# A change to a kernel

A Trainium2 kernel in raw Bass. Each change is traced through the code before it is run; then its result is given, and at the end why.

## The inputs

From the reference program:

~~~python
D_MODEL = 2048
BATCH = 1
SEQ = 256
DEPTH = 2
D_MIX = D_MODEL
N_GROUPS = 4
GROUP_W = D_MIX // N_GROUPS
HEAD_DIM = 128
N_HEADS = GROUP_W // HEAD_DIM
DIFF_QK_DIM = HEAD_DIM // 2
MOBA_BLOCK = 256
MOBA_TOPK = 3
MOBA_Q_CHUNK = 64
GLA_DK = HEAD_DIM // 2
GLA_DV = HEAD_DIM
GLA_RANK = 16
GLA_TAU = 16.0
GLA_CHUNK = 64
Q_BLOCK = 128
ROPE_THETA = 500000.0
ROPE_FRACTION = 4
RMS_EPS = 1e-6
FOX_F_BIAS_CENTER = 3.0
SEGMENTS = (
    ("fox_q", GROUP_W), ("fox_k", GROUP_W), ("fox_v", GROUP_W),
    ("fox_f", N_HEADS), ("fox_g", GROUP_W),
    ("diff_q", GROUP_W), ("diff_k", GROUP_W), ("diff_v", GROUP_W), ("diff_g", GROUP_W),
    ("moba_q", GROUP_W), ("moba_k", GROUP_W), ("moba_v", GROUP_W), ("moba_g", GROUP_W),
    ("gla_q", N_HEADS * GLA_DK), ("gla_k", N_HEADS * GLA_DK), ("gla_v", N_HEADS * GLA_DV),
    ("gla_a", GLA_RANK), ("gla_g", GROUP_W),
)
D_IN = sum(w for _, w in SEGMENTS)
DEPTH_2 = 1
CTX_LEN = 256
GRID_W = 64
A_HEAD = 64
def setup_inputs(seed=0):
    out = dict(first_inputs(seed))
    for name, value in second_inputs(seed + 1).items():
        if name != "x":
            out[name + "_2"] = value
    return out
def setup_inputs(seed=0):
    import zlib
    import numpy as np
    out = dict(_drawn_inputs(seed))
    spreads = {}
    factors = {'fox_fb': 52.304,
     'diff_norm_g': 8.0,
     'gla_ba': 3.149,
     'gla_norm_g': 6.823,
     'final_norm_g': 2.768,
     'ctx_2': 3.105,
     'c_ctx_2': 5.013,
     'rwkv_w_up_2': 8.0,
     'rwkv_a0_2': 2.951,
     'rwkv_a_up_2': 3.345,
     'rwkv_k_k_2': 64.0,
     'rwkv_k_a_2': 31.842,
     'rwkv_ln_w_2': 17.936,
     'rwkv_ln_b_2': 64.0,
     'gdn_a_log_2': 2.833,
     'gdn_norm_w_2': 16.785,
     'norm2_w_2': 3.283}
    for name, (base, spread) in spreads.items():
        noise = np.random.default_rng([zlib.crc32(name.encode()), seed]).standard_normal(out[name].shape)
        drawn = base * np.exp(spread * noise) if base else spread * noise
        out[name] = jnp.asarray(drawn.astype(out[name].dtype))
    for name, factor in factors.items():
        out[name] = (out[name] * factor).astype(out[name].dtype)
    return out
~~~

## The kernel

This version passes the check below. Parts that the changes do not touch are left out, as marked.

~~~python
import concourse.bass as bass
from concourse import mybir
from contextlib import ExitStack
import math
import numpy as np
F32 = mybir.dt.float32
FR = mybir.dt.float32r
U8 = mybir.dt.uint8
ALU = mybir.AluOpType
ACT = mybir.ActivationFunctionType
AX = mybir.AxisListType
mult, add, sub = ALU.mult, ALU.add, ALU.subtract
# ... lines 13 to 29 left out
CST = {}
# ... lines 31 to 41 stand in the diff
    c = np.zeros((128, CSTN), np.float32)
    def put(name, v):
        o, w = CST[name]
        c[:, o:o + w] = v
    put("ident", a == b)
# ... lines 47 to 56 left out
    for nm, rot, width, pn in (("d", 16, 64, "permd"), ("m", 32, 128, "permm")):
# ... lines 58 to 60 left out
        C = np.ones((128, 256), np.float32)
        S = np.zeros((128, 256), np.float32)
# ... lines 63 to 74 left out
    put("scan", sc[None, :])
    ty = np.zeros((128, 6))
# ... lines 77 to 79 left out
        ty[:, 4 + q] = i % 2 == q
# ... lines 81 to 105 stand in the diff
        self.n, self.at, self.known, self.sems = {}, {}, known, sems
    def mark(self, sem, *event):
        step = 16 if sem.startswith("dma_") else 1
        self.n[sem] = self.n.get(sem, 0) + step
        if event:
            self.at[event] = (sem, self.n[sem])
        return (self.sems[sem] if self.sems else sem, step)
    def done(self, *event):
        return self.known[event] if self.known is not None else None
    def last(self, sem):
        return (sem, self.n[sem]) if self.n.get(sem) else None
class Waits:
    def __init__(self, e, counts):
        self.e, self.counts, self.seen = e, counts, {}
    def wait_ge(self, point):
        if point is None:
            return
        sem, value = point
        if self.counts.sems is not None and self.seen.get(sem, 0) < value:
            self.e.wait_ge(self.counts.sems[sem], value)
            self.seen[sem] = value
class Count:
    def then_inc(self, sem, step):
        return self
# ... lines 130 to 133 left out
class Ring:
    def __init__(self, name, bufs):
        self.name, self.bufs, self.n = name, bufs, 0
    def take(self):
        u = self.n
        self.n += 1
        return self.bufs[u % len(self.bufs)], u
    def before(self, u):
        return ("free", self.name, u - len(self.bufs))
class Weave:
    def __init__(self):
        self.said = set()
    def run(self, *streams, behind=None):
        left = list(streams)
# ... lines 148 to 156 left out
def together(*streams):
    left = list(streams)
# ... lines 159 to 179 left out
def program(nc, W, WSM, LORA, PARd, CSTd, MSKd, CTX, XIN, XS, OUT):
    ctx = ExitStack()
    with ctx:
# ... lines 183 to 199 left out
        def C(name, i=0, n=None):
            o, m = CST[name]
            return cst[:, o + i:o + i + (m if n is None else n)]
        def M(name, i=0, n=None):
            o, m = MSK[name]
            return msk8[:, o + i:o + i + (m if n is None else n)]
        ident, ones, bones = C("ident"), C("ones"), C("bones")
        def bc(ap, n):
            return ap[:, None, :].broadcast_to([ap.shape[0], n, ap.shape[1]])
# ... lines 209 to 226 left out
            def alloc(m):
                at[0] += m
                assert at[0] <= n, (name, at[0])
                return whole[:, at[0] - m:at[0]]
# ... lines 231 to 268 left out
        B, D, R, G, K, Z = Mem(), Mem(), Mem(), Mem(), Mem(), Mem()
        with ExitStack() as keep:
# ... lines 271 to 274 left out
            with ExitStack() as st:
# ... lines 276 to 302 left out
                R.d = []
# ... lines 304 to 313 stand in the diff
                R.y, R.s = R.z[:, 0:256], R.a[:, 0:256]
# ... lines 315 to 318 left out
                G.Y = {"q": xbuf(256), "k": xbuf(512), "v": xbuf(512), "z": xbuf(256)}
# ... lines 320 to 327 stand in the diff
                G.mring = [alloc(2048) for _ in range(2)]
# ... lines 329 to 360 left out
        counts = Counts()
# ... lines 362 to 371 left out
        def mark(sem, *event):
            return counts.mark(sem, *event)
        def done(*event):
            return counts.done(*event)
        def last(sem):
            return counts.last(sem)
        def free(ring, u):
            return counts.done(*ring.before(u)) if u >= len(ring.bufs) else None
        def ends(engine, stage):
            for sem in counts.n:
                if sem.startswith(engine + "_"):
# ... lines 383 to 393 left out
        def tensor(e):
            w = Waits(e, counts)
            weave = Weave()
            PJ, AT, MD, GL, DR, PB, MB = rings()
            def mm(out, lhsT, rhs, start, stop):
                return e.matmul(out, lhsT, rhs, start=start, stop=stop)
# ... lines 400 to 461 left out
            def spread(ring, tag, sm, n, heads):
# ... lines 463 to 465 left out
                wd = 128 // heads
# ... lines 467 to 585 left out
            def gla(l):
# ... lines 587 to 618 left out
                for h in range(4):
# ... lines 620 to 624 left out
                    hs = slice(128 * h, 128 * h + 128)
# ... lines 626 to 664 left out
            def feed_a():
                for c in range(8):
                    for j, key in enumerate("rkv"):
# ... lines 668 to 705 stand in the diff
# ... lines 706 to 753 left out
            def chain(c, d):
                g, ring = R.d[d], DR[d]
                for i, q in enumerate(ORDER[d]):
# ... lines 757 to 760 left out
                    w.wait_ge(done("AK", c, d))
                    w.wait_ge(done("Vt", c))
                    mm(b[:, 0:128], g.KK[:, s], g.H, True, False)
                    for k in range(2):
                        t = mm(b[:, 64 * k:64 * k + 64], g.AK[:, 512 * k + 128 * q:512 * k + 128 * q + 128],
                               R.Vt[:, q, 64 * k:64 * k + 64], False, k == 1)
# ... lines 767 to 773 stand in the diff
# ... lines 774 to 783 left out
                    if q < 2:
                        b, u = ring.take()
                        w.wait_ge(free(ring, u))
                        w.wait_ge(done("RK", c, d))
                        mm(b[:, 0:128], g.H, g.Rd[:, s], True, False)
                        for k in range(2):
                            o = b[64 * k:64 * k + 64, 0:128]
                            ua = slice(256 * k + 128 * q, 256 * k + 128 * q + 128)
                            mm(o, R.Vt[:, q, 64 * k:64 * k + 64], g.RK[:, ua], False, False)
                            t = mm(o, g.U[:, 64 * k:64 * k + 64], g.RB[:, ua], False, True)
                        t.then_inc(*mark("pe_chain", "cy", c, d, i))
                    yield
# ... lines 796 to 802 stand in the diff
# ... lines 803 to 848 left out
            def whole_b(h, d):
# ... lines 850 to 870 left out
                for q in range(2):
                    s = slice(128 * q, 128 * q + 128)
                    mm(b[:, s], G.kb[:, s], G.qb[:, s], True, True)
                for q in range(2):
# ... lines 875 to 881 stand in the diff
                    w.wait_ge(free(ring, u))
                    w.wait_ge(done("S", h, d, i))
# ... lines 884 to 890 stand in the diff
# ... lines 891 to 895 left out
                    if q < 2:
# ... lines 897 to 899 left out
                        w.wait_ge(done("AT", h, d))
                        mm(b[:, 0:128], g.S, g.qs[:, s], True, False)
                        mm(b[:, 0:128], g.U, g.AT[:, s], False, True).then_inc(*mark("pe_chain", "go", h, d, i))
# ... lines 903 to 993 left out
        def scalar(e):
            w = Waits(e, counts)
            weave = Weave()
            PJ, AT, MD, GL, DR, PB, MB = rings()
            def af(out, a, func, scale=1.0, bias=0.0):
                return e.activation(out, a, func, scale=scale, bias=bias)
            def cp(out, a, scale=1.0):
                return e.activation(out, a, ACT.Copy, scale=scale)
# ... lines 1002 to 1154 left out
            def gla(l):
# ... lines 1156 to 1220 left out
            def small_projections():
# ... lines 1222 to 1235 left out
                for m in range(2):
                    w.wait_ge(done("shift", 2 + m))
                    af(D.sg[:, m, :], D.sg[:, m, :], ACT.Tanh, scale=0.5).then_inc(*mark("act_rwkv", "sgt", m))
            def feed_a():
                for c in range(8):
                    for j, key in enumerate("rkv"):
                        def ev(b, u, key=key, c=c):
                            w.wait_ge(done("mixed", key, c - 1)) if c else w.wait_ge(done("zrfree", 3))
                            cp(D.Z[key][:, 0:b.shape[1]], b).then_inc(*mark("act_rwkv", "free", "pj", u))
                            counts.at[("z", key, c)] = counts.last("act_rwkv")
# ... lines 1246 to 1272 stand in the diff
                w.wait_ge(done("lw", c, d))
                w.wait_ge(done("zfree", c, d))
                w.wait_ge(done("w0h"))
                af(R.z, b, ACT.Tanh, scale=0.5, bias=R.w0h[:, 8 * d + c:8 * d + c + 1]).then_inc(*mark("act_rwkv", "free", ring.name, u))
                counts.at[("zt", c, d)] = counts.last("act_rwkv")
                b, u = ring.take()
                w.wait_ge(done("la", c, d))
                af(R.a, b, ACT.Tanh, scale=0.5, bias=R.a0h[:, 8 * d + c:8 * d + c + 1]).then_inc(*mark("act_rwkv", "free", ring.name, u))
# ... lines 1281 to 1283 left out
                af(g.es[:, 0:4], g.es[:, 0:4], ACT.Exp).then_inc(*mark("act_rwkv", "es", c, d))
# ... lines 1285 to 1312 left out
            def chain(c, d):
                g, ring = R.d[d], DR[d]
                for i, q in enumerate(ORDER[d]):
# ... lines 1316 to 1324 left out
                    if i < 3:
# ... lines 1326 to 1336 left out
                        t.then_inc(*mark("act_rwkv", "free", ring.name, uses))
                        counts.at[("H", c, d, i + 1)] = counts.last("act_rwkv")
                    else:
                        b2, u2 = ring.take()
                        w.wait_ge(done("cy", c, d, i))
                        cp(g.Y[:, s], b2[:, 0:128]).then_inc(*mark("act_rwkv", "free", ring.name, u2))
                        counts.at[("Y", c, d)] = counts.last("act_rwkv")
                    yield
# ... lines 1345 to 1351 stand in the diff
                    yield from weave.until(("z", c))
# ... lines 1353 to 1356 left out
                    af(R.z, R.kkn, ACT.Square).then_inc(*mark("act_rwkv", "sq", ("kk", c)))
# ... lines 1358 to 1360 left out
                    cp(R.Vt, b.rearrange("p (q c) -> p q c", q=4)).then_inc(*mark("act_rwkv", "free", "d1", u))
# ... lines 1362 to 1398 left out
            def whole_b(h, d):
# ... lines 1400 to 1408 left out
                for q in range(4):
                    s = slice(128 * q, 128 * q + 128)
                    t = cp(g.Ke[:, s], G.kt[:, s], G.b["eend"][:, q, col:col + 1])
                t.then_inc(*mark("act_gdn", "Ke", h, d))
# ... lines 1413 to 1415 left out
                w.wait_ge(done("AT", h, d))
# ... lines 1417 to 1423 stand in the diff
                    yield
                    w.wait_ge(done("gu", h, d, i))
                    cp(g.U, b[:, 128:256], G.b["beta"][:, q, col:col + 1]).then_inc(*mark("act_gdn", "free", ring.name, u))
                    counts.at[("gU", h, d, i)] = counts.last("act_gdn")
# ... lines 1428 to 1430 left out
                    if q < 2:
                        b, u = ring.take()
                        w.wait_ge(done("go", h, d, i))
                        cp(g.O[:, s], b[:, 0:128]).then_inc(*mark("act_gdn", "free", ring.name, u))
# ... lines 1435 to 1562 left out
        def vector(e):
            w = Waits(e, counts)
            weave = Weave()
            PJ, AT, MD, GL, DR, PB, MB = rings()
# ... lines 1567 to 1569 left out
            def own(sem):
                w.wait_ge(last(sem))
# ... lines 1572 to 1607 left out
                ts(sm[:, 0:n], b[:, 0:n], c1, c2, mult, add).then_inc(*mark(sem, "free", ring.name, u))
# ... lines 1609 to 1684 left out
            def attend(l):
                V = "dve_layer"
                for i, (g, h) in enumerate(HEADS):
# ... lines 1688 to 1694 left out
                    use = []
# ... lines 1696 to 1756 left out
            def gla(l):
# ... lines 1758 to 1775 left out
                def take_scores(lv):
                    w.wait_ge(done("gsc", l, lv))
                    own(V)
                    mk = M("gla", 128 * (lv if lv >= 0 else 7), 128)
# ... lines 1780 to 1783 left out
                for lv in range(7, -2, -1):
                    if lv < 6:
                        take_scores(lv + 1)
                    if lv >= 0:
                        wd = 1 << lv
# ... lines 1789 to 1846 left out
            e.tensor_copy(L.sc[:, :, 0:2], scv).then_inc(*mark("dve_mod", "msc", "L"))
# ... lines 1848 to 1863 left out
            def shift(n, dst, z, rows, both, sem, *event):
                N = 512 if both else 256
# ... lines 1866 to 1898 left out
            def feed_a():
                for c in range(8):
                    for j, key in enumerate("rkv"):
# ... lines 1902 to 1951 stand in the diff
# ... lines 1952 to 1960 left out
                if d == 0:
                    e.tensor_tensor_scan(cc, C("scan"), z, 0.0, mult, add).then_inc(*mark(V))
                else:
                    e.tensor_tensor_scan(cc[:, ::-1], C("scan"), z[:, ::-1], 0.0, mult, add).then_inc(*mark(V))
# ... lines 1965 to 2008 left out
            def scores(c, d):
# ... lines 2010 to 2013 left out
                for nm, dst in (("NA", g.NA), ("AK", g.AK)):
                    use = [ring.take(), ring.take()]
                    yield
                    w.wait_ge(done("s" + nm, c, d))
                    w.wait_ge(done("rz"))
# ... lines 2019 to 2027 stand in the diff
                for k, (b, u) in enumerate(use):
                    for j, dst in enumerate((g.RB, g.RK)):
                        t = e.copy_predicated(dst[:, 256 * k:256 * k + 256].rearrange("p (u t) -> p u t", u=2), bc(im, 2),
                                              b[:, 256 * j:256 * j + 256].rearrange("p (u t) -> p u t", u=2))
                    t.then_inc(*mark(V, "free", ring.name, u))
                counts.at[("RK", c, d)] = counts.last(V)
            def chain(c, d):
                g, ring = R.d[d], DR[d]
                e.memset(g.H, 0.0).then_inc(*mark("dve_rwkv", "H", c, d, 0))
# ... lines 2037 to 2045 left out
# ... lines 2046 to 2052 stand in the diff
                for c in range(8):
# ... lines 2054 to 2112 left out
            tt(D.mu4, bcl(P("mu"), 6), bc(C("type"), 28), mult).then_inc(*mark(V))
            ts(D.mu1, P("mu"), -1.0, 1.0, mult, add).then_inc(*mark(V))
# ... lines 2115 to 2121 stand in the diff
            weave.run(branch_a(), feed_a())
# ... lines 2123 to 2128 left out
            def whole_b(h, d):
# ... lines 2130 to 2139 left out
                yield
# ... lines 2141 to 2152 stand in the diff
                tt(g.AT, g.dec[:, 0:256], b[:, 0:256], mult).then_inc(*mark(V, "AT", h, d))
                counts.at[("gfree", h + 1, d)] = counts.last(V)
                yield
# ... lines 2156 to 2162 stand in the diff
                    b, u = ring.take()
# ... lines 2164 to 2179 left out
            def branch_b():
                V = "dve_gdn"
                for h in range(8):
                    yield from weave.until(("y", h))
                    for key, dst, n in (("q", G.qb, h), ("k", G.kb, 8 + h), ("v", G.vb, 16 + h)):
                        weave.said.add(("yfree", key, h))
                        N = 256 if key == "q" else 512
                        zv = G.Y[key].rearrange("p (s t) -> p s t", t=256)
                        wd = G.t1[:, 0:N]
# ... lines 2189 to 2235 left out
            def modulation_b():
                for n in range(8, 24):
                    for g in range(4):
# ... lines 2239 to 2243 left out
                        if g == 0:
                            w.wait_ge(done("modsum", n - 1))
                            e.tensor_copy(G.macc, b).then_inc(*mark("dve_mod", "free", "mb", u))
                        else:
                            own("dve_mod")
                            tt(G.macc, G.macc, b, add).then_inc(*mark("dve_mod", "free", "mb", u))
                    counts.at[("macc", n)] = counts.last("dve_mod")
# ... lines 2251 to 2253 left out
                    modded(b, u, n, "mb")
# ... lines 2255 to 2260 stand in the diff
            w.wait_ge(done("gln"))
# ... lines 2262 to 2264 left out
            stt(G.b["g"], G.b["g"], -1.0, bc(G.ea, 4), mult, mult).then_inc(*mark(V, "g"))
# ... lines 2266 to 2351 left out
        def gpsimd(e):
# ... lines 2353 to 2392 left out
                    e.tensor_tensor(r, r, C("C" + g[0]), mult).then_inc(*mark("pool_layer", "ropec", l, n))
# ... lines 2394 to 2409 left out
            def gla(l):
# ... lines 2411 to 2451 left out
            def feed(n, step, key, freed, per):
                for c in range(8):
                    for j in per:
# ... lines 2455 to 2478 stand in the diff
                for c in range(8):
# ... lines 2480 to 2485 left out
                    yield
# ... lines 2487 to 2496 stand in the diff
                    yield
# ... lines 2498 to 2500 left out
            root(("S", 1), small(1), 2)
# ... lines 2502 to 2508 stand in the diff
                g = G.d[d]
                yield
                w.wait_ge(done("dece", h, d))
                e.tensor_tensor(g.gl.rearrange("p (u t) -> p u t", u=4), g.dec.rearrange("p (u t) -> p u t", u=4),
                                bc(C("strict", 128 * d, 128), 4), mult).then_inc(*mark("pool_gdn", "decs", h, d))
                yield
                w.wait_ge(last("pool_gdn"))
# ... lines 2516 to 2522 stand in the diff
                for h in range(8):
# ... lines 2524 to 2530 left out
                    root(("k", h), small(3), 4)
# ... lines 2532 to 2539 stand in the diff
                    yield
# ... lines 2541 to 2544 left out
# ... lines 2545 to 2551 stand in the diff
# ... lines 2552 to 2660 left out
        for s, (kind, stage, h) in enumerate(TILES):
# ... lines 2662 to 2669 stand in the diff
        known = counts.at
        sems = {name: ctx.enter_context(nc.semaphore("s_" + name)) for name in counts.n}
        counts.n, counts.at, counts.known, counts.sems = {}, {}, known, sems
# ... lines 2673 to 2698 left out
def layout(inp):
# ... lines 2700 to 2741 left out
    def put(name, v, i=0):
        o = PAR[name][0] + i
        par[:v.shape[0], o:o + v.shape[1]] = v
# ... lines 2745 to 2789 left out
    cst, mk = constants()
# ... lines 2791 to 2808 left out
~~~

## The check

Each version is built for the chip and then run in the instruction-level simulator with its race detector on. The run must end, and the outputs must be finite and agree with the reference within bounds. A version can fail by a data race, a semaphore race, a deadlock, NaN or inf, wrong values, a read of memory that it has not written, or a refusal by the build. The simulator fills memory that was never written with NaN and refuses most reads of bytes that still belong to an earlier tile.

## Change 1, to the kernel above

~~~diff
--- before.py
+++ after.py
@@ -31,11 +31,11 @@
 CSTN = 0
 for _n, _w in (("ident", 128), ("ones", 128), ("bones", 128), ("LE", 128), ("GT", 128), ("GE", 128), ("LT", 128),
                ("G1", 256), ("mask3", 384), ("permd", 128), ("permm", 128), ("Cd", 256), ("Sd", 256), ("Cm", 256),
-               ("Sm", 256), ("scan", 512), ("type", 6), ("strict", 256), ("incl", 256), ("sel", 2)):
+               ("Sm", 256), ("scan", 512), ("type", 6), ("strict", 256), ("incl", 256), ("sel", 2), ("id64", 64)):
     CST[_n] = (CSTN, _w)
     CSTN += _w
-MSK = {"strict": (0, 256), "incl": (256, 256), "lev": (512, 896), "xt0": (1408, 128), "gla": (1536, 1024)}
-MSKN = 2560
+MSK = {"strict": (0, 256), "incl": (256, 256), "lev": (512, 384), "xt0": (896, 64), "gla": (960, 1024)}
+MSKN = 1984
 def constants():
     i = np.arange(128)
     a, b = i[:, None], i[None, :]
@@ -81,25 +81,27 @@
     put("type", ty)
     st = np.concatenate([a < b, a > b], 1)
     inc = np.concatenate([a <= b, a >= b], 1)
+    put("id64", a[:, 0:1] % 64 == b[:, 0:64])
     put("sel", np.stack([i % 32 == 0, i % 32 == 1], 1))
     put("strict", st)
     put("incl", inc)
     m = np.zeros((128, MSKN), np.uint8)
     m[:, 0:256] = st
     m[:, 256:512] = inc
-    j = np.arange(64)
+    j = np.arange(32)
+    r = i[:, None] % 64
     for d in range(2):
-        for lv in range(7):
+        for lv in range(6):
             w = 1 << lv
             s = (j // w) * 2 * w + d * w + j % w
-            ok = (i[:, None] // (2 * w) == s[None, :] // (2 * w)) & ((i[:, None] // w) % 2 != (s[None, :] // w) % 2)
-            m[:, 512 + (d * 7 + lv) * 64:512 + (d * 7 + lv) * 64 + 64] = ok
+            ok = (r // (2 * w) == s[None, :] // (2 * w)) & ((r // w) % 2 != (s[None, :] // w) % 2)
+            m[:, 512 + (d * 6 + lv) * 32:512 + (d * 6 + lv) * 32 + 32] = ok
         tcol = 2 * j + 1 - d
-        m[:, 1408 + d * 64:1408 + d * 64 + 64] = (i[:, None] // 2 == tcol[None, :] // 2) & (i[:, None] != tcol[None, :])
+        m[:, 896 + d * 32:896 + d * 32 + 32] = (r // 2 == tcol[None, :] // 2) & (r != tcol[None, :])
     for lv in range(7):
         w = 1 << lv
-        m[:, 1536 + lv * 128:1536 + lv * 128 + 128] = (a // (2 * w) == b // (2 * w)) & ((a // w) % 2 == 0) & ((b // w) % 2 == 1)
-    m[:, 1536 + 896:1536 + 1024] = a == b
+        m[:, 960 + lv * 128:960 + lv * 128 + 128] = (a // (2 * w) == b // (2 * w)) & ((a // w) % 2 == 0) & ((b // w) % 2 == 1)
+    m[:, 960 + 896:960 + 1024] = a == b
     return c, m
 class Counts:
     def __init__(self, known=None, sems=None):
@@ -304,10 +306,10 @@
                 for d in range(2):
                     g = Mem()
                     kb_ = alloc(1024)
-                    g.Kd, g.Bd, g.X = kb_[:, 0:512], kb_[:, 512:1024], kb_
+                    g.Kd, g.Bd = g.X, g.XP = kb_[:, 0:512], kb_[:, 512:1024]
                     g.KK, g.Rd, g.Kt, g.Bt = alloc(512), alloc(256), alloc(512), alloc(512)
                     g.NA, g.AK, g.RK, g.RB, g.XT = alloc(1024), alloc(1024), alloc(512), alloc(512), alloc(1024)
-                    g.Q = [alloc(1024) for _ in range(2)]
+                    g.Q = [alloc(512) for _ in range(2)]
                     g.H, g.R, g.U, g.es = alloc(128), alloc(128), alloc(128), alloc(8)
                     g.Y = xbuf(256)
                     R.d.append(g)
@@ -320,8 +322,8 @@
                 G.d = []
                 for d in range(2):
                     g = Mem()
-                    g.NA, g.AT, g.X, g.XT = alloc(512), alloc(256), alloc(512), alloc(512)
-                    g.Q = [alloc(512) for _ in range(2)]
+                    g.NA, g.AT, g.X, g.XP, g.XT = alloc(512), alloc(256), alloc(256), alloc(256), alloc(512)
+                    g.Q = [alloc(256) for _ in range(2)]
                     g.S, g.R, g.U = alloc(128), alloc(128), alloc(128)
                     g.dec, g.gl, g.qs, g.Ke, g.O = alloc(512), alloc(512), alloc(256), alloc(512), alloc(256)
                     G.d.append(g)
@@ -668,38 +670,49 @@
                         yield from weave.until(*([("zfree", key, c - 1)] if c else []))
                         yield from plain(SB + 4 + 3 * c + j, 0, 256 if key == "r" else 512, 3)
                     weave.said.add(("z", c))
-            def inverse(tag, ring, NA, X, XT, Q, n):
-                sl = [slice(128 * u, 128 * u + 128) for u in range(4 * n)]
-                for lv in range(7):
-                    for q in range(n):
-                        b, u = ring.take()
-                        w.wait_ge(free(ring, u))
-                        w.wait_ge(done("NA", tag, q))
-                        w.wait_ge(done("X", tag, lv - 1, q)) if lv else None
-                        for i in range(4):
-                            s = sl[4 * q + i]
-                            t = mm(b[:, 128 * i:128 * i + 128], NA[:, s], ident if lv == 0 else X[:, s], True, True)
-                        t.then_inc(*mark("pe_inv", "iq", tag, lv, q))
-                    yield
-                    if lv == 0:
-                        continue
-                    for q in range(n):
-                        w.wait_ge(done("Q", tag, lv, q))
-                        w.wait_ge(done("XT", tag, lv - 1, q))
-                        if lv < 6:
-                            b, u = ring.take()
-                            w.wait_ge(free(ring, u))
-                            for i in range(4):
-                                s = sl[4 * q + i]
-                                t = mm(b[:, 128 * i:128 * i + 128], XT[:, s], Q[lv % 2][:, s], True, True)
-                            t.then_inc(*mark("pe_inv", "ix", tag, lv, q))
-                        b, u = ring.take()
-                        w.wait_ge(free(ring, u))
-                        for i in range(4):
-                            s = sl[4 * q + i]
-                            t = mm(b[:, 128 * i:128 * i + 128], Q[lv % 2][:, s], XT[:, s], True, True)
-                        t.then_inc(*mark("pe_inv", "it", tag, lv, q))
-                    yield
+            def inverse(tag, ring, NA, X, XP, Q, n):
+                d = tag[-1]
+                halves = [slice(0, 64), slice(64, 128)]
+                me, other = halves[d], halves[1 - d]
+                def bank():
+                    b, u = ring.take()
+                    w.wait_ge(free(ring, u))
+                    return b
+                def diagonal(b, left, right, wide):
+                    for u in range(n):
+                        for h in halves:
+                            lt = left[h, 128 * u + h.start:128 * u + h.stop] if wide else left[h, 64 * u:64 * u + 64]
+                            rt = C("id64")[h, :] if right is None else right[h, 64 * u:64 * u + 64]
+                            t = mm(b[h, 64 * u:64 * u + 64], lt, rt, True, True)
+                    return t
+                w.wait_ge(done("NA", tag))
+                diagonal(bank(), NA, None, True).then_inc(*mark("pe_inv", "iq", tag, 0))
+                yield
+                for lv in range(1, 6):
+                    b = bank()
+                    w.wait_ge(done("X", tag, lv - 1))
+                    diagonal(b, NA, X, True).then_inc(*mark("pe_inv", "iq", tag, lv))
+                    yield
+                    b = bank()
+                    w.wait_ge(done("Q", tag, lv))
+                    w.wait_ge(done("XT", tag, lv - 1))
+                    diagonal(b, XP, Q[lv % 2], False).then_inc(*mark("pe_inv", "ix", tag, lv))
+                    diagonal(bank(), Q[lv % 2], XP, False).then_inc(*mark("pe_inv", "it", tag, lv))
+                    yield
+                b = bank()
+                w.wait_ge(done("X", tag, 5))
+                for u in range(n):
+                    t = mm(b[other, 64 * u:64 * u + 64], NA[me, 128 * u + other.start:128 * u + other.stop],
+                           X[me, 64 * u:64 * u + 64], True, True)
+                t.then_inc(*mark("pe_inv", "iq", tag, 6))
+                yield
+                b = bank()
+                w.wait_ge(done("Q", tag, 6))
+                w.wait_ge(done("XT", tag, 5))
+                for u in range(n):
+                    t = mm(b[me, 64 * u:64 * u + 64], X[other, 64 * u:64 * u + 64], XP[other, 64 * u:64 * u + 64], True, True)
+                t.then_inc(*mark("pe_inv", "it", tag, 6))
+                yield
             def prep(c, d):
                 g, ring = R.d[d], DR[d]
                 b, u = ring.take()
@@ -767,7 +780,9 @@
                     t.then_inc(*mark("pe_chain", "cr", c, d, i))
                     yield
                     w.wait_ge(done("R", c, d, i))
-                    w.wait_ge(done("XT", (c, d), 6, 1))
+                    w.wait_ge(done("XT", (c, d), 6))
+                    w.wait_ge(done("XTa", (c, d)))
+                    w.wait_ge(done("XTp", (c, d)))
                     for k in range(2):
                         t = mm(b[:, 128 + 64 * k:192 + 64 * k], g.XT[:, 512 * k + 128 * q:512 * k + 128 * q + 128],
                                g.R[:, 64 * k:64 * k + 64], True, True)
@@ -796,7 +811,7 @@
             def whole_a(c, d):
                 g = R.d[d]
                 yield from scores(c, d)
-                yield from inverse((c, d), DR[d], g.NA, g.X, g.XT, g.Q, 2)
+                yield from inverse((c, d), DR[d], g.NA, g.X, g.XP, g.Q, 8)
                 yield from chain(c, d)
             def branch_a():
                 for c in range(8):
@@ -875,7 +890,7 @@
                     t = mm(b[:, 256 + 128 * q:384 + 128 * q], G.b["g"][:, q, col:col + 1].broadcast_to([128, 128]), b_m, True, True)
                 t.then_inc(*mark("pe_score", "kq", h, d))
                 yield
-                yield from inverse(("g", h, d), ring, g.NA, g.X, g.XT, g.Q, 1)
+                yield from inverse(("g", h, d), ring, g.NA, g.X, g.XP, g.Q, 4)
                 for i, q in enumerate(ORDER[d]):
                     s = slice(128 * q, 128 * q + 128)
                     b, u = ring.take()
@@ -884,7 +899,9 @@
                     mm(b[:, 0:128], G.kb[:, s], g.S, True, True).then_inc(*mark("pe_chain", "gr", h, d, i))
                     yield
                     w.wait_ge(done("gR", h, d, i))
-                    w.wait_ge(done("XT", ("g", h, d), 6, 0))
+                    w.wait_ge(done("XT", ("g", h, d), 6))
+                    w.wait_ge(done("XTa", ("g", h, d)))
+                    w.wait_ge(done("XTp", ("g", h, d)))
                     mm(b[:, 128:256], g.XT[:, s], g.R, True, True).then_inc(*mark("pe_chain", "gu", h, d, i))
                     yield
                     w.wait_ge(done("gU", h, d, i))
@@ -1246,27 +1263,31 @@
                         yield from weave.until(*([("zfree", key, c - 1)] if c else []))
                         yield from plain(SB + 4 + 3 * c + j, 256 if key == "r" else 512, 3, ev)
                     weave.said.add(("z", c))
-            def inverse(tag, ring, X, XT, n, sem):
-                for lv in range(7):
-                    for q in range(n):
-                        ring.take()
-                    yield
-                    if lv == 0:
-                        continue
-                    use = []
-                    for q in range(n):
-                        use.append(ring.take() if lv < 6 else None)
-                        ring.take()
+            def inverse(tag, ring, X, XP, XT, n, sem):
+                d = tag[-1]
+                e_ = slice(64 - 64 * d, 128 - 64 * d)
+                ring.take()
+                yield
+                for lv in range(1, 6):
+                    ring.take()
+                    yield
+                    b, u = ring.take()
+                    ring.take()
                     yield
                     wd = 1 << lv
-                    d = tag[-1]
-                    for q in range(n):
-                        if lv < 6:
-                            b, u = use[q]
-                            w.wait_ge(done("ix", tag, lv, q))
-                            xq = X[:, 512 * q:512 * q + 512]
-                            cp(region(xq, wd, d), region(b, wd, d)).then_inc(*mark(sem, "free", ring.name, u))
-                            counts.at[("X", tag, lv, q)] = counts.last(sem)
+                    w.wait_ge(done("ix", tag, lv))
+                    cp(region(X, wd, d), region(b[:, 0:64 * n], wd, d)).then_inc(*mark(sem, "free", ring.name, u))
+                    counts.at[("X", tag, lv)] = counts.last(sem)
+                b, u = ring.take()
+                yield
+                w.wait_ge(done("iq", tag, 6))
+                cp(X[e_, :], b[e_, 0:64 * n]).then_inc(*mark(sem, "free", ring.name, u))
+                counts.at[("Q", tag, 6)] = counts.last(sem)
+                w.wait_ge(done("XT", tag, 5))
+                cp(XT[64:128, :].rearrange("p (u s) -> p u s", u=n)[:, :, 64:128], XP[64:128, :].rearrange("p (u s) -> p u s", u=n)).then_inc(
+                    *mark(sem, "XTa", tag))
+                ring.take()
+                yield
             def prep(c, d):
                 g, ring = R.d[d], DR[d]
                 b, u = ring.take()
@@ -1345,7 +1366,7 @@
             def whole_a(c, d):
                 g = R.d[d]
                 yield from scores(c, d)
-                yield from inverse((c, d), DR[d], g.X, g.XT, 2, "act_rwkv")
+                yield from inverse((c, d), DR[d], g.X, g.XP, g.XT, 8, "act_rwkv")
                 yield from chain(c, d)
             def branch_a():
                 for c in range(8):
@@ -1417,7 +1438,7 @@
                 af(g.qs, b[:, 256:512], ACT.Exp).then_inc(*mark("act_gdn", "free", ring.name, u))
                 counts.at[("qse", h, d)] = counts.last("act_gdn")
                 yield
-                yield from inverse(("g", h, d), ring, g.X, g.XT, 1, "act_gdn")
+                yield from inverse(("g", h, d), ring, g.X, g.XP, g.XT, 4, "act_gdn")
                 for i, q in enumerate(ORDER[d]):
                     s = slice(128 * q, 128 * q + 128)
                     b, u = ring.take()
@@ -1902,50 +1923,51 @@
                         yield from weave.until(*([("zfree", key, c - 1)] if c else []))
                         yield from plain(SB + 4 + 3 * c + j, 256 if key == "r" else 512, 3)
                     weave.said.add(("z", c))
-            def inverse(tag, ring, NA, X, XT, Q, n, sem, before):
+            def inverse(tag, ring, NA, X, XP, XT, Q, n, sem, before):
                 d = tag[-1]
-                def tile4(ap, wd):
-                    return ap.rearrange("p (n w) -> p n w", w=wd)[:, None, :, :].broadcast_to([128, 4, 64 // wd, wd])
+                me, e_ = slice(64 * d, 64 * d + 64), 64 - 64 * d
+                def tiled(ap, wd):
+                    return ap.rearrange("p (n w) -> p n w", w=wd)[:, None, :, :].broadcast_to([ap.shape[0], n, 32 // wd, wd])
                 for point in before:
                     w.wait_ge(point)
-                for x in (X, XT):
-                    e.tensor_copy(x.rearrange("p (u s) -> p u s", u=4 * n), bc(ident, 4 * n)).then_inc(*mark(sem))
-                for lv in range(7):
+                for x in (X, XP):
+                    e.tensor_copy(x.rearrange("p (u s) -> p u s", u=n), bc(C("id64"), n)).then_inc(*mark(sem))
+                own(sem)
+                m0 = M("xt0", d * 32, 32)[:, None, :].broadcast_to([128, n, 32])
+                for h in (0, 64):
+                    hs = slice(h, h + 64)
+                    xv = XP[hs, :].rearrange("p (u n two) -> p u n two", u=n, two=2)[:, :, :, 1 - d]
+                    nv = NA[hs, :].rearrange("p (u n two) -> p u n two", u=n, two=2)[:, :, h // 2:h // 2 + 32, 1 - d]
+                    e.copy_predicated(xv, m0[hs], nv).then_inc(*mark(sem))
+                counts.at[("XT", tag, 0)] = counts.last(sem)
+                for lv in range(6):
                     wd = 1 << lv
-                    mk = tile4(M("lev", (d * 7 + lv) * 64, 64), wd)
-                    use = [ring.take() for _ in range(n)]
-                    yield
-                    for q in range(n):
-                        s = slice(512 * q, 512 * q + 512)
-                        b, u = use[q]
-                        w.wait_ge(done("iq", tag, lv, q))
-                        if lv == 0:
-                            own(sem)
-                            e.copy_predicated(region(X[:, s], wd, d), mk, region(b, wd, d)).then_inc(*mark(sem, "free", ring.name, u))
-                            counts.at[("X", tag, 0, q)] = counts.last(sem)
-                            m0 = M("xt0", d * 64, 64)[:, None, :].broadcast_to([128, 4, 64])
-                            xv = XT[:, s].rearrange("p (u n two) -> p u n two", u=4, two=2)[:, :, :, 1 - d]
-                            nv = NA[:, s].rearrange("p (u n two) -> p u n two", u=4, two=2)[:, :, :, 1 - d]
-                            e.copy_predicated(xv, m0, nv).then_inc(*mark(sem, "XT", tag, 0, q))
-                        else:
-                            w.wait_ge(done("qf", tag, lv - 2, q))
-                            e.copy_predicated(region(Q[lv % 2][:, s], wd, d), mk, region(b, wd, d)).then_inc(
-                                *mark(sem, "free", ring.name, u))
-                            counts.at[("Q", tag, lv, q)] = counts.last(sem)
+                    mk = tiled(M("lev", (d * 6 + lv) * 32, 32), wd)
+                    b, u = ring.take()
+                    yield
+                    w.wait_ge(done("iq", tag, lv))
+                    src = region(b[:, 0:64 * n], wd, d)
                     if lv == 0:
+                        e.copy_predicated(region(X, wd, d), mk, src).then_inc(*mark(sem, "free", ring.name, u))
+                        counts.at[("X", tag, 0)] = counts.last(sem)
                         continue
-                    use = []
-                    for q in range(n):
-                        if lv < 6:
-                            ring.take()
-                        use.append(ring.take())
-                    yield
-                    for q in range(n):
-                        s = slice(512 * q, 512 * q + 512)
-                        b, u = use[q]
-                        w.wait_ge(done("it", tag, lv, q))
-                        e.tensor_copy(region(XT[:, s], wd, 1 - d), region(b, wd, 1 - d)).then_inc(*mark(sem, "free", ring.name, u))
-                        counts.at[("XT", tag, lv, q)] = counts.last(sem)
+                    w.wait_ge(done("qf", tag, lv - 2))
+                    e.copy_predicated(region(Q[lv % 2], wd, d), mk, src).then_inc(*mark(sem, "free", ring.name, u))
+                    counts.at[("Q", tag, lv)] = counts.last(sem)
+                    ring.take()
+                    b, u = ring.take()
+                    yield
+                    w.wait_ge(done("it", tag, lv))
+                    e.tensor_copy(region(XP, wd, 1 - d), region(b[:, 0:64 * n], wd, 1 - d)).then_inc(*mark(sem, "free", ring.name, u))
+                    counts.at[("XT", tag, lv)] = counts.last(sem)
+                ring.take()
+                yield
+                b, u = ring.take()
+                yield
+                w.wait_ge(done("it", tag, 6))
+                e.tensor_copy(XT[me, :].rearrange("p (u s) -> p u s", u=n)[:, :, e_:e_ + 64],
+                              b[me, 0:64 * n].rearrange("p (u s) -> p u s", u=n)).then_inc(*mark(sem, "free", ring.name, u))
+                counts.at[("XT", tag, 6)] = counts.last(sem)
             def prep(c, d):
                 V = "dve_rwkv"
                 g, ring = R.d[d], DR[d]
@@ -2019,9 +2041,7 @@
                     for k, (b, u) in enumerate(use):
                         e.copy_predicated(dst[:, 512 * k:512 * k + 512].rearrange("p (u t) -> p u t", u=4), bc(sm, 4),
                                           b.rearrange("p (u t) -> p u t", u=4)).then_inc(*mark(V, "free", ring.name, u))
-                        if nm == "NA":
-                            counts.at[("NA", (c, d), k)] = counts.last(V)
-                    counts.at[(nm, c, d)] = counts.last(V)
+                    counts.at[("NA", (c, d)) if nm == "NA" else ("AK", c, d)] = counts.last(V)
                 use = [ring.take(), ring.take()]
                 yield
                 w.wait_ge(done("sR", c, d))
@@ -2046,7 +2066,7 @@
             def whole_a(c, d):
                 g = R.d[d]
                 yield from scores(c, d)
-                yield from inverse((c, d), DR[d], g.NA, g.X, g.XT, g.Q, 2, "dve_rwkv", [done("sR", c, d), done("tBt", c, d)])
+                yield from inverse((c, d), DR[d], g.NA, g.X, g.XP, g.XT, g.Q, 8, "dve_rwkv", [done("sR", c, d), done("tBt", c, d)])
                 yield from chain(c, d)
             def branch_a():
                 V = "dve_rwkv"
@@ -2115,7 +2135,7 @@
             ts(R.w0h, P("w0"), 0.5, None, mult, None).then_inc(*mark(V))
             ts(R.a0h, P("a0"), 0.5, None, mult, None).then_inc(*mark(V, "w0h"))
             for d in range(2):
-                for x in (R.d[d].NA, R.d[d].AK, R.d[d].RK, R.d[d].RB):
+                for x in (R.d[d].NA, R.d[d].AK, R.d[d].RK, R.d[d].RB, R.d[d].XT):
                     e.memset(x, 0.0).then_inc(*mark(V, "rz"))
                 e.memset(R.d[d].H, 0.0).then_inc(*mark(V))
             weave.run(small_projections())
@@ -2141,12 +2161,12 @@
                 w.wait_ge(done("kk", h, d))
                 w.wait_ge(done("decs", h, d))
                 w.wait_ge(done("nbeta"))
-                w.wait_ge(done("it", ("g", h - 1, d), 6, 0)) if h else None
+                w.wait_ge(done("iq", ("g", h - 1, d), 6)) if h else None
                 for q in range(4):
                     s = slice(128 * q, 128 * q + 128)
                     t = stt(g.NA[:, s], g.gl[:, s], G.b["nbeta"][:, q, col:col + 1], b[:, s], mult, mult)
                 t.then_inc(*mark(V, "free", ring.name, u))
-                counts.at[("NA", ("g", h, d), 0)] = counts.last(V)
+                counts.at[("NA", ("g", h, d))] = counts.last(V)
                 b, u = ring.take()
                 w.wait_ge(done("kq", h, d))
                 w.wait_ge(done("deci", h, d))
@@ -2156,7 +2176,7 @@
                 w.wait_ge(done("qse", h, d))
                 tt(g.qs, g.qs, G.qb, mult).then_inc(*mark(V, "qs", h, d))
                 own(V)
-                yield from inverse(("g", h, d), ring, g.NA, g.X, g.XT, g.Q, 1, V, [done("gu", h - 1, d, 3)] if h else [])
+                yield from inverse(("g", h, d), ring, g.NA, g.X, g.XP, g.XT, g.Q, 4, V, [done("gu", h - 1, d, 3)] if h else [])
                 e.memset(g.S, 0.0).then_inc(*mark(V, "S", h, d, 0))
                 for i, q in enumerate(ORDER[d]):
                     s = slice(128 * q, 128 * q + 128)
@@ -2255,6 +2275,8 @@
             V = "dve_gdn"
             w.wait_ge(done("ya", 7))
             e.memset(G.sc, 0.0).then_inc(*mark("dve_mod"))
+            for d in range(2):
+                e.memset(G.d[d].XT, 0.0).then_inc(*mark("dve_mod", "gxz"))
             own("dve_mod")
             e.tensor_copy(G.sc[:, :, 0:2], scv).then_inc(*mark("dve_mod", "msc", "B"))
             tt(G.b["g"], D.ab[:, :, 0:16], bc(P("dtb"), 4), add).then_inc(*mark(V, "g0"))
@@ -2455,24 +2477,27 @@
                         yield from weave.until(*([(freed, j, c - 1)] if c else []))
                         yield from plain(step)
                     weave.said.add((key, c))
-            def inverse(tag, Q, n, sem):
+            def inverse(tag, XP, XT, Q, n, sem):
                 d = tag[-1]
-                for lv in range(7):
-                    yield
-                    if lv == 0:
-                        continue
+                yield
+                for lv in range(1, 6):
+                    yield
                     yield
                     wd = 1 << lv
-                    idv = ident.rearrange("p (n two w) -> p n two w", two=2, w=wd)[:, :, d, :][:, None, :, :].broadcast_to(
-                        [128, 4, 64 // wd, wd])
-                    for q in range(n):
-                        w.wait_ge(done("it", tag, lv, q))
-                        e.tensor_copy(region(Q[lv % 2][:, 512 * q:512 * q + 512], wd, d), idv).then_inc(*mark(sem, "qf", tag, lv, q))
+                    same = C("id64").rearrange("p (n two w) -> p n two w", two=2, w=wd)[:, :, d, :][:, None, :, :].broadcast_to(
+                        [128, n, 32 // wd, wd])
+                    w.wait_ge(done("it", tag, lv))
+                    e.tensor_copy(region(Q[lv % 2], wd, d), same).then_inc(*mark(sem, "qf", tag, lv))
+                yield
+                w.wait_ge(done("XT", tag, 5))
+                e.tensor_copy(XT[0:64, :].rearrange("p (u s) -> p u s", u=n)[:, :, 0:64],
+                              XP[0:64, :].rearrange("p (u s) -> p u s", u=n)).then_inc(*mark(sem, "XTp", tag))
+                yield
             def whole_a(c, d):
                 yield
                 yield
                 yield
-                yield from inverse((c, d), R.d[d].Q, 2, "pool_rwkv")
+                yield from inverse((c, d), R.d[d].XP, R.d[d].XT, R.d[d].Q, 8, "pool_rwkv")
                 for _ in range(12):
                     yield
             def branch_a():
@@ -2487,10 +2512,8 @@
                     for _ in range(8):
                         yield
                     for d in range(2):
-                        for lv in (-1, 0):
-                            for q in range(2):
-                                point = ("qf", (c - 1, d), lv + 6, q) if c else ("qid", d)
-                                counts.at[("qf", (c, d), lv, q)] = counts.at[point]
+                        for lv, old in ((-1, 5), (0, 4)):
+                            counts.at[("qf", (c, d), lv)] = counts.at[("qf", (c - 1, d), old) if c else ("qid", d)]
                     yield from together(whole_a(c, 0), whole_a(c, 1))
                     yield
                     root(("y", c), small(2), 4)
@@ -2502,7 +2525,7 @@
             w.wait_ge(done("w0h"))
             for d in range(2):
                 for Q in R.d[d].Q:
-                    e.tensor_copy(Q.rearrange("p (u s) -> p u s", u=8), bc(ident, 8)).then_inc(*mark("pool_rwkv", "qid", d))
+                    e.tensor_copy(Q.rearrange("p (u s) -> p u s", u=8), bc(C("id64"), 8)).then_inc(*mark("pool_rwkv", "qid", d))
             weave.run(small_projections())
             weave.run(branch_a(), feed(3, 3, "z", "zfree", "rkv"))
             def whole_b(h, d):
@@ -2516,7 +2539,7 @@
                 e.tensor_tensor(g.dec[:, 0:256].rearrange("p (u t) -> p u t", u=2), g.dec[:, 0:256].rearrange("p (u t) -> p u t", u=2),
                                 bc(C("incl", 128 * d, 128), 2), mult).then_inc(*mark("pool_gdn", "deci", h, d))
                 yield
-                yield from inverse(("g", h, d), g.Q, 1, "pool_gdn")
+                yield from inverse(("g", h, d), g.XP, g.XT, g.Q, 4, "pool_gdn")
                 for _ in range(12):
                     yield
             def branch_b():
@@ -2532,8 +2555,8 @@
                     yield
                     yield
                     for d in range(2):
-                        for lv in (-1, 0):
-                            counts.at[("qf", ("g", h, d), lv, 0)] = counts.at[("qf", ("g", h - 1, d), lv + 6, 0) if h else ("gqid", d)]
+                        for lv, old in ((-1, 5), (0, 4)):
+                            counts.at[("qf", ("g", h, d), lv)] = counts.at[("qf", ("g", h - 1, d), old) if h else ("gqid", d)]
                     yield from together(whole_b(h, 0), whole_b(h, 1))
                     root(("o", h), small(2), 2)
                     yield
@@ -2545,7 +2568,7 @@
             w.wait_ge(done("ya", 7))
             for d in range(2):
                 for Q in G.d[d].Q:
-                    e.tensor_copy(Q.rearrange("p (u s) -> p u s", u=4), bc(ident, 4)).then_inc(*mark("pool_gdn", "gqid", d))
+                    e.tensor_copy(Q.rearrange("p (u s) -> p u s", u=4), bc(C("id64"), 4)).then_inc(*mark("pool_gdn", "gqid", d))
             behind = modulation_b()
             weave.run(branch_b(), feed(4, 1, "y", "yfree", "qkvz"), behind=behind)
             weave.run(behind)
@@ -2662,8 +2685,7 @@
             if kind == "split":
                 tile_of[(stage, h)], tile_of[(stage, h + 1)] = (s, 0), (s, 1)
         def region(buf, wd, side):
-            n = buf.shape[1] // 128
-            return buf.rearrange("p (u n two w) -> p u n two w", u=n, two=2, w=wd)[:, :, :, side, :]
+            return buf.rearrange("p (u n two w) -> p u n two w", two=2, w=wd, n=32 // wd)[:, :, :, side, :]
         engines = (sync, tensor, vector, scalar, gpsimd)
         for program_of in engines:
             program_of(Count())
~~~

### Trace

1. Hunks in order.
 - Constants: adds `id64` (64 columns). The masks shrink: `lev` is 384 columns at 512, `xt0` 64 at 896, `gla` 1024 at 960.
 - Allocation: `g.X`, `g.XP` take the bytes of `g.Kd`, `g.Bd`. The Q buffers are 64 columns per unit. The G set gains `XP`.
 - Tensor `inverse`: 64x64 diagonal blocks for levels 0 to 5, then one off-diagonal block at level 6.
 - Chains: two extra waits, `XTa` and `XTp`.
 - Scalar, vector, gpsimd `inverse`: new copies into XT and a new `qf` mapping.
 - `rz` and `gxz` memsets of XT.
 - `region` now assumes 64-column units.

2. Mask layout. `lev` holds 2 directions x 6 levels x 32 = 384, so it ends at 896. `xt0` ends at 960, and 960+1024 = 1984 = `MSKN`. The fill offsets match these. `id64` compares [128,1] with [1,64] and gives a stacked identity, width 64.

3. Chained assignment. `g.Kd, g.Bd = g.X, g.XP = kb_[:, 0:512], kb_[:, 512:1024]` binds both pairs to the same tuple. 512 = 8 units x 64. For G, X and XP are 256 = 4 x 64. Q is 512 and 256, matching `u=8` and `u=4` in the identity fills. R memory falls by 1024 columns per direction and G's per-direction sum falls by 512, while the constants rise by 256 bytes per partition. No space question arises.

4. `region`. With `n=32//wd`, u = width/64. For wd=1: u x 32 x 2 x 1; wd=4: u x 8 x 2 x 4; wd=32: u x 1 x 2 x 32. The PSUM source `b[:, 0:64 * n]` is 512 columns (one bank) or 256. The mask from `tiled` is [128, n, 32//wd, wd], equal to the region shape. Any `region` call in left-out code is not visible.

5. Does the block algebra give the right inverse? The old last level formed Q = masked NA^T X, then Q^T XT. For d=0, `me`=0:64 and `other`=64:128; NA is strict a<b, so `NA[me, other]` is the nonzero block.
 - Level 6: `b[other]` = NA[me,other]^T X[me], stored by scalar in `X[e_, :]`, with e_=64:128 = other.
 - Then `b[me]` = X[other]^T XP[other], copied by vector to `XT[me]`, columns 64:128. This is the transposed lower block the old full product gave.
 - For d=1, me=64:128, `e_` in scalar is 0:64 and in vector is 0; NA strict a>b is nonzero at [64:128, 0:64]. It is consistent.

6. Level 0 of XP. `nv` views NA as 64 column pairs and slices `h // 2:h // 2 + 32`: 0:32 for rows 0-63, 32:64 for rows 64-127, the diagonal block. `m0[hs]` is [64,n,32]. `r != tcol` with r = row mod 64 is the former mask per half. The shapes agree.

7. Are all bytes of XT written before the chain reads full 128x128 blocks? Pool writes [0:64, 0:64], scalar writes [64:128, 64:128], vector writes the one off block. The remaining block comes from the memset (`R.d[d].XT` in the `rz` list, `G.d[d].XT` under `gxz`), and nothing rewrites it. The chain waits `XT`,6 plus `XTa` plus `XTp`, so all three writers are covered.

8. Order of memset and later writers. For R, `own(sem)` in vector's `inverse` covers the memset; scalar and pool first touch XT after `done("XT", tag, 5)`, later on the same vector semaphore. For G, `own("dve_mod")` follows the `gxz` memsets, so vector's later `dve_gdn` increments carry the order. Pool and vector both wait `done("ya", 7)` before first writing G buffers. The overlay lines are left out.

9. Ring takes. PE: 1, then 3 per level for lv 1-5, then 2 = 18. Scalar: 1 + 5x3 + 2 = 18. Vector: 1 + 5x3 + 2 = 18. Use 0 (iq) is freed by vector; iq lv 1-5 by vector, ix by scalar, it by vector; iq6 by scalar and it6 by vector. Every use is freed once, by the engine that reads it. Yields are 1+10+2 = 13 on PE, scalar, vector and pool alike; the old code had 7+6 = 13.

10. Wait cycle? PE iq at lv waits `X`,lv-1 (scalar; vector for 0). Vector's Q waits iq and `qf` lv-2. PE ix/it wait Q and `XT`,lv-1; scalar's X waits ix; pool's `qf` waits it. At level 6 scalar waits iq6 and `XT`,5, both earlier, and PE it6 waits scalar's Q6. Each edge points back.

11. `qf` carry-over. Level 1 asks -1, mapped to the previous 5 (Q[1]); level 2 asks 0, mapped to the previous 4 (Q[0]). Those are the last uses: lv 5 is odd, lv 4 even. First round uses `qid` or `gqid`. Pool restores the masked columns from `id64`, shape [128, n, 32//wd, wd].

12. Reuse hazards on XP. Scalar `XTa` and pool `XTp` now read XP. For G, vector's next init waits `gu`(h-1,d,3), and PE issued gu only after both. For R, `before` has `sR`(c,d), issued on PE after chain c-1, which waited both. The writers of Kd and Bd in `prep` stand in left-out lines; nothing is claimed about them.
 X[e_] overwritten by scalar: last PE readers are the iq matmuls, and scalar waits iq6. The Trainium skill's tensor page says matmuls complete in program order, so earlier iq reads are finished.
 NA reuse for G: the wait moves from it6 to iq6, and iq6 is now NA's last PE reader. Vector's own NA read precedes in level 0, ahead of that iq6 chain.

13. Event names. `("NA", (c, d))` matches `done("NA", tag)`; `("NA", ("g", h, d))` likewise. `XT`,tag,6 lost its q index in both chains. `XTa` and `XTp` are marked with tag. Printed uses all resolve.

14. PE tiles and PSUM. `diagonal` alternates rows 0-63 into partitions 0-63 and rows 64-127 into 64-127 of one bank. Could the two row tiles collide? The Trainium skill's PSUM page quotes a vendor warning that different row tiles must not access one bank together, but its measured collision is within one bank and quadrant, and different quadrants run clean in its pair tests of different engines. These two row tiles never share a quadrant. Some doubt remains over how strict the checker is. Starts 0 and 64 are legal row and column tiles, with lhsT and rhs on the same partitions. Every matmul starts and stops, so cleared bits harm no open group. Level 6 uses one row tile per bank.

15. Same-engine order in vector: the X and XP inits precede `own(sem)` and then the predicated copies. The lv1 XP copy follows it1, which waited `XT`,0. Scalar's Q6 write over X follows iq6, which waited scalar's own `X`,5. Concurrent XT writers touch disjoint blocks: d=1 vector columns 0:64 and scalar columns 64:128 of rows 64-127.

16. Weighing. No printed line yields a fault. The riskiest new access is the full-block read of `g.XT`, assembled by three engines and a memset; `w.wait_ge(done("XTa", (c, d)))` and its `XTp` neighbour close it. Remaining risk lies in the left-out Kd/Bd writers and the two row tiles per bank. The forecast is a pass.

Verdict before the run: it passes the check (chance of passing: 80 in 100).

### Result

The version passed the check. It also gave the right result on a Trainium2 chip.

## Why change 1 passed

A near version failed with a data race:

~~~text
RaceCondition: Serialization hazard (Pool instruction with Q7 core 4 reading SBUF partitions 64-79 then Pool instruction with Q7 core 0 reading SBUF partitions 64-79): the earlier instruction is Pool instruction #393 and engine Pool is only synchronized with Pool instructions through #389 when the current instruction issues; two Q7 cores both reading, or both writing, the same 16 SBUF partitions at the same time can corrupt data and hang the Pool engine (seen on trn2 hardware). Make the Pool engine wait for the earlier instruction's completion before it issues the current one.
Earlier instruction:
[cut]
~~~

From that version to this one:

~~~diff
--- before.py
+++ after.py
@@ -1285,5 +1285,5 @@
                 counts.at[("Q", tag, 6)] = counts.last(sem)
                 w.wait_ge(done("XT", tag, 5))
-                cp(XT[0:64, :].rearrange("p (u s) -> p u s", u=n)[:, :, 0:64], XP[0:64, :].rearrange("p (u s) -> p u s", u=n)).then_inc(
+                cp(XT[64:128, :].rearrange("p (u s) -> p u s", u=n)[:, :, 64:128], XP[64:128, :].rearrange("p (u s) -> p u s", u=n)).then_inc(
                     *mark(sem, "XTa", tag))
                 ring.take()
@@ -2491,6 +2491,6 @@
                 yield
                 w.wait_ge(done("XT", tag, 5))
-                e.tensor_copy(XT[64:128, :].rearrange("p (u s) -> p u s", u=n)[:, :, 64:128],
-                              XP[64:128, :].rearrange("p (u s) -> p u s", u=n)).then_inc(*mark(sem, "XTp", tag))
+                e.tensor_copy(XT[0:64, :].rearrange("p (u s) -> p u s", u=n)[:, :, 0:64],
+                              XP[0:64, :].rearrange("p (u s) -> p u s", u=n)).then_inc(*mark(sem, "XTp", tag))
                 yield
             def whole_a(c, d):
~~~

The place most easily broken is Pool's new half-height copy. It follows full-height Pool copies such as `e.tensor_copy(region(Q[lv % 2], wd, d), same)`, with no wait on Pool's own completion between them: `w.wait_ge(done("XT", tag, 5))` waits on Vector.

The message gives the deciding rule: two Q7 cores must not both read, or both write, the same 16 SBUF partitions at the same time. Cores are counted from the operand's start partition. In a copy starting at partition 0, core 4 has partitions 64-79; in one starting at 64, core 0 has them. The Trainium skill's GPSIMD page adds that consecutive Pool instructions are no barrier between cores.

The near version had Pool copy `XP[64:128, :]` into `XT[64:128, :]`. That matches the message: core 4, then core 0, both reading 64-79, with Pool synchronized only through #389 while #393 was outstanding. The printed part of the message does not name the source lines; #393 is likely a full-height refill reading `id64`.

The passing version gives Pool `XT[0:64, :]` and `XP[0:64, :]`, so each core keeps the partitions it has in a copy starting at 0. The half starting at 64 goes to Scalar, `cp(XT[64:128, :]`, which does not run on the Q7 cores. Both halves are still written.

The trace in hindsight. The forecast was right. The pass rested on steps 7 to 12 (coverage of XT, ring counts, no wait cycle, reuse) with step 14. The recount agrees: 18 takes on PE, Scalar and Vector, 13 yields on each of the four engines, and masks ending at 1984.

The trace never asked which Q7 core serves which partitions, so the hazard that broke the near version was not closed. Step 7 states "Pool writes [0:64, 0:64]" without testing that start, and step 16 ranks the full read of `g.XT` as riskiest.

Step 12 left the `Kd`/`Bd` writers open because their lines are left out. Step 14 left open two row tiles in one bank. The simulator run found no race in either, and the chip run gave the right result for this kernel.

To carry over. When a change adds a Pool instruction on part of the partitions, count its Q7 cores from the operand's start partition and compare them with the Pool instructions still unfinished.
